# A change to a kernel

A Trainium2 kernel in Tile. Each change is traced through the code before it is run; then its result is given, and at the end why.

## The inputs

From the reference program:

~~~python
D_MODEL = 1024
BATCH = 1
SEQ = 1024
DEPTH = 1
GRID_W = 64
CTX_LEN = 256
NA_HEADS = 8
NA_DH = 64
NA_W = NA_HEADS * NA_DH
NA_KH = 8
NA_KW = 16
GDN_HEADS = 4
GDN_DK = 128
GDN_DV = 128
GDN_W = GDN_HEADS * GDN_DV
GDN_QKV_W = 2 * GDN_HEADS * GDN_DK + GDN_W
GDN_CHUNK = 64
CONV_K = 5
ROPE_AXIS_DIM = GDN_DK // 2
ROPE_BASE = 10000.0
EPS = 1e-6
MIX_W = NA_W + GDN_W
IN_WIDTHS = (NA_W, NA_W, NA_W, NA_W, GDN_QKV_W, GDN_W, 2 * GDN_HEADS, 2 * GDN_HEADS)
IN_DIM = sum(IN_WIDTHS)
IN_SPLITS = tuple(int(s) for s in np.cumsum(IN_WIDTHS)[:-1])
kernel_name = 'hybrid_natten_gdn_diffusion_block'
_drawn_inputs = setup_inputs
def setup_inputs(seed: int = 0) -> dict:
    key = jax.random.key(seed)
    ks = jax.random.split(key, 16)
    f32 = jnp.float32
    nrm = lambda kk, shape, s: jax.random.normal(kk, shape, f32) * s
    x = nrm(ks[0], (BATCH, SEQ, D_MODEL), 1.0)
    c = nrm(ks[1], (BATCH, D_MODEL), 1.0)
    ctx = nrm(ks[2], (BATCH, CTX_LEN, D_MODEL), 1.0)
    c_ctx = nrm(ks[3], (D_MODEL,), 1.0)
    w_ada = nrm(ks[4], (DEPTH, D_MODEL, 3 * D_MODEL), 0.5 * D_MODEL ** -0.5)
    b_ada = nrm(ks[5], (DEPTH, 3 * D_MODEL), 0.01)
    g_pre = 1.0 + nrm(ks[6], (DEPTH, D_MODEL), 0.02)
    g_post = 1.0 + nrm(ks[7], (DEPTH, D_MODEL), 0.02)
    w_in = nrm(ks[8], (DEPTH, D_MODEL, IN_DIM), D_MODEL ** -0.5)
    conv_w = nrm(ks[9], (DEPTH, CONV_K, GDN_QKV_W), CONV_K ** -0.5)
    rpb = nrm(ks[10], (DEPTH, NA_HEADS, 2 * NA_KH - 1, 2 * NA_KW - 1), 0.1)
    A_log = jnp.log(jax.random.uniform(ks[11], (DEPTH, 2, GDN_HEADS), f32, 1.0, 16.0))
    dt = jnp.exp(jax.random.uniform(ks[12], (DEPTH, 2, GDN_HEADS), f32,
                                    math.log(1e-3), math.log(1e-1)))
    dt_bias = dt + jnp.log(-jnp.expm1(-dt))
    gdn_norm_w = 1.0 + nrm(ks[13], (DEPTH, GDN_DV), 0.02)
    w_out = nrm(ks[14], (DEPTH, MIX_W, D_MODEL), MIX_W ** -0.5)
    return {'x': x, 'c': c, 'ctx': ctx, 'c_ctx': c_ctx, 'w_ada': w_ada, 'b_ada': b_ada,
            'g_pre': g_pre, 'g_post': g_post, 'w_in': w_in, 'conv_w': conv_w, 'rpb': rpb,
            'A_log': A_log, 'dt_bias': dt_bias, 'gdn_norm_w': gdn_norm_w, 'w_out': w_out}
def setup_inputs(seed=0):
    import zlib
    import numpy as np
    out = dict(_drawn_inputs(seed))
    spreads = {}
    factors = {'b_ada': 4.821, 'g_pre': 6.551, 'g_post': 8.0, 'rpb': 8.0, 'gdn_norm_w': 8.0}
    for name, (base, spread) in spreads.items():
        noise = np.random.default_rng([zlib.crc32(name.encode()), seed]).standard_normal(out[name].shape)
        drawn = base * np.exp(spread * noise) if base else spread * noise
        out[name] = jnp.asarray(drawn.astype(out[name].dtype))
    for name, factor in factors.items():
        out[name] = (out[name] * factor).astype(out[name].dtype)
    return out
~~~

## The kernel

This version passes the check below. Parts that the changes do not touch are left out, as marked.

~~~python
import math
from contextlib import ExitStack
import ml_dtypes
import numpy as np
import concourse.bass as bass
import concourse.tile as tile
from concourse import mybir
from concourse._compat import with_exitstack
F32 = mybir.dt.float32
F32R = mybir.dt.float32r
I32 = mybir.dt.int32
AF = mybir.ActivationFunctionType
ALU = mybir.AluOpType
AX = mybir.AxisListType
PSUM = bass.MemoryType.PSUM
DRAM = bass.MemoryType.DRAM
P = 128
D = 1024
S = 1024
CT = 256
KC = 8
EPS = 1e-6
NEG = -1.0e30
NCOLS = (24, 32, 32, 24)
KCOL0 = (0, 8, 24, 40)
GCOL0 = (8, 0, 0, 0)
CTYPE = (0, 1, 1, 2)
GW = 497
RPB_FRONT = 136
RPB_LEN = 136 + 3720 + 136
SKEW = RPB_LEN + 240
# ... lines 32 to 70 left out
MOFF = {}
# ... lines 72 to 76 left out
MTOT = _o
W_PARTS = ([((1288, 248), (4096, 16)), ((0, P), (512, P)), ((1024, 264),)]
           + [((c, P),) for c in [1536] + [P * j + o for j in range(1, 4) for o in (0, 512, 1536)]
              + [2048 + P * j for j in range(12)] + [3584 + P * j for j in range(4)]])
W_OFF = {}
# ... lines 82 to 85 left out
def by_partition(w):
    return w.reshape(KC, P, -1).transpose(1, 0, 2)
def layout_inputs(inp):
# ... lines 89 to 110 left out
    return {k: np.ascontiguousarray(v) for k, v in arrays.items()}
def bc(ap, shape):
    return ap.to_broadcast(shape)
W_ORDER = [0, 3, 1, 2, 4, 5, 6, 7]
class K:
    def __init__(self, tc, I, out, dbg=None):
        self.tc, self.nc, self.I, self.out = tc, tc.nc, I, out
        self.dbg = dbg or {}
        self.na_first = None
        self.gm = {}
        self.gate = self.after = None
    def order(self, r, before):
        self.tc.add_manual_dep(r.ins, before, mybir.DependencyInfo(mybir.DependencyClass.NoSync,
                               mybir.DependencyReason.DATA), reason="order on a queue")
    def load(self, dst, src, gate=None):
        r = self.nc.sync.dma_start(dst, src)
        self.last_load = r.ins.name
        gate = gate or self.gate
        if gate:
            self.order(r, gate)
    def dump(self, name, ap):
        if name in self.dbg:
            self.nc.sync.dma_start(self.dbg[name], ap)
    def rsqrt(self, pool, x, n, tag, eps):
        y = pool.tile([P, n], F32, name=f"rq_y_{tag}", tag=f"rq_y{n}")
        self.nc.gpsimd.tensor_scalar(y, x, eps, None, ALU.add)
        self.nc.gpsimd.tensor_tensor(y, y, bc(self.mhalf, [P, n]), ALU.pow)
        return y
    def setup(self, ctx):
        tc, nc, I = self.tc, self.nc, self.I
        self.cp = ctx.enter_context(tc.tile_pool(name="cp", bufs=1, side="left"))
        self.dp = ctx.enter_context(tc.tile_pool(name="dp", bufs=1, space=DRAM))
        cp = self.cp
        c128 = cp.tile([P, 3 * P + 2], F32, name="c128")
# ... lines 145 to 149 left out
        self.cols = cp.tile([P, 117], F32, name="cols")
        self.gg_dram = self.dp.tile([1, D], F32, name="gg_dram")
        self.nwh = cp.tile([P, 1], F32, name="nwh")
        self.ones = cp.tile([P, 1], F32, name="ones")
        nc.gpsimd.memset(self.ones, 1.0)
        self.mhalf = cp.tile([P, 1], F32, name="mhalf")
        nc.gpsimd.memset(self.mhalf, -0.5)
    def phase0(self):
        tc, nc, I = self.tc, self.nc, self.I
        cp = self.cp
        self.hh = self.hp.tile([P, KC, S], F32R, name="hh")
        self.hl = self.hp.tile([P, KC, S], F32R, name="hl")
        self.chh = self.hp.tile([P, KC, CT], F32R, name="chh")
        self.chl = self.hp.tile([P, KC, CT], F32R, name="chl")
        np_, vp, ps = self.np, self.vp, self.ps
        self.v_dram = self.dp.tile([4, 64, 4, 512], F32, name="v_dram")
        self.gates = np_.tile([P, 10, 16], F32, name="gates")
        self.vcx = np_.tile([P, 2, 512], F32, name="vcx")
        with tc.tile_pool(name="p0", bufs=1, side="right", reuse_waits="tile") as p0:
            vt = p0.tile([P, P], F32, name="vt")
            nc.sync.dma_start(vt[:117], I["vecs"])
            pv = ps.tile([P, 512], F32, name="pv", tag="ta", bufs=3)
# ... lines 172 to 175 left out
            th = p0.tile([P, 16], F32, name="th")
            sc = self.sc = self.np.tile([P, 8, 32], F32, name="sc")
# ... lines 178 to 182 left out
            ss = p0.tile([P, 4], F32, name="ss")
            raw = p0.tile([P, KC, 512], F32, name="raw")
            xt = {}
            g0, g1 = [2, 3, 4, 5], [6, 7, 8, 9]
            def chain(dst, src):
                self.load(dst, src)
                self.gate = self.last_load
            def load_x(t):
                x = p0.tile([P, D], F32, name=f"x{t}", tag="x", bufs=4)
                chain(x, I["x"][(t - 2) * P:(t - 1) * P, :])
                sq = p0.tile([P, D], F32, name=f"sq{t}", tag="sq", bufs=1)
                nc.scalar.activation(sq, x, AF.Square, accum_out=ss[:, t - 2:t - 1])
                xt[t] = x
            def norms(ts, rb, ss):
                n = len(ts)
                r = self.rsqrt(p0, ss, n, f"x{ts[0]}", D * EPS)
                rr = p0.tile([P, D], F32, name=f"rr{ts[0]}", tag="sq", bufs=1).rearrange("p (a b) -> p a b", b=P)
                nc.vector.tensor_scalar(rr[:, :n, :], bc(r[:, :n].unsqueeze(2), [P, n, P]), float(D) ** 0.5, None, ALU.mult)
                pt = ps.tile([P, 512], F32, name=f"prr{ts[0]}", tag="tb", bufs=2)
                for i in range(n):
                    nc.tensor.transpose(pt[:, i * P:(i + 1) * P], rr[:, i, :], self.ident)
                nc.scalar.copy(rb, pt[:, :n * P])
            def turn(t, k):
                tag, bufs = (("ta", 3), ("pj", 3))[k > 0]
                pt = ps.tile([P, 4, P], F32, name=f"pt{t}_{k}", tag=tag, bufs=bufs)
                for i in range(4):
                    nc.tensor.transpose(pt[:, i, :], xt[t][:, (k + i) * P:(k + i + 1) * P], self.ident)
                return pt
            def modulate(rw, hi, lo, k, w, rb, alt=True):
                m = hi.shape[-1]
                a, b = am[:, k, w:w + 1], ab[k // 2][:, 0, k % 2, w:w + 1]
                nc.vector.scalar_tensor_tensor(rw, rw, a, rb[:, :m], ALU.mult, ALU.mult)
                if k % 2 and alt:
                    nc.scalar.activation(rw, rw, AF.Identity, bias=b)
                    nc.scalar.copy(hi, rw)
                    nc.gpsimd.tensor_tensor(lo, rw, hi.bitcast(F32), ALU.subtract)
                else:
                    nc.scalar.activation(hi, rw, AF.Identity, bias=b)
                    nc.vector.scalar_tensor_tensor(lo, rw, b, hi.bitcast(F32), ALU.add, ALU.subtract)
# ... lines 222 to 225 left out
            rbt = lambda nm: p0.tile([P, 512], F32, name=f"rb{nm}", tag="rb", bufs=2)
            rb = rbt("a")
            am = p0.tile([P, 8, 2], F32, name="am")
            ab = []
            wt = {c: p0.tile([P, KC, 2 * P], F32R, name=f"wqk_{c}") for c in "hl"}
            wv = ([], [])
            wqk = [tuple([w[:, k, P * i:P * i + P] for k in range(KC)] for w in wt.values()) for i in range(2)]
            at = lambda nm, tag, b: ps.tile([P, 512], F32, name=nm, tag=tag, bufs=b)
# ... lines 234 to 236 left out
            def ada(q):
                par = at(f"par{q}", "tb", 2)
                for k2 in range(0, KC, 2):
                    wa = p0.tile([P, 2, 2, 256], F32, name=f"wada{q}{k2}", tag="wada", bufs=7)
# ... lines 241 to 254 left out
                rows = p0.tile([P, 512], F32, name=f"rows{q}", tag="rows", bufs=1)
# ... lines 256 to 261 left out
                abh = p0.tile([P, 2, 2, 2], F32, name=f"ab{q}")
# ... lines 263 to 271 left out
            def products(q):
                ks = range(2 * q, 2 * q + 2)
                for t in g0:
                    self.mm_tok(pvs[t][:, :264], wv, 0, 264, self.nat_tok(t - 2), ks)
                for i in range(2):
                    if i == 0 and q + 1 in (3,):
                        self.after = sels[q + 1]
                    self.mm_qk(pqk[i], wqk[i], i, 0, ks)
            def load_rows(src, nm, ss, tag, bufs):
                for i in range(src.shape[0] // P):
                    x = p0.tile([P, D], F32, name=f"xr{nm}{i}", tag=tag, bufs=bufs)
                    chain(x, src[i * P:i * P + P, :])
                    nc.scalar.activation(x, x, AF.Square, accum_out=ss[:, i:i + 1])
            def load_t(src, nm, tag, bufs, kk):
                r = []
                for k in range(0, KC, kk):
                    w = p0.tile([P, kk, D // kk], F32, name=f"xt{nm}{k}", tag=tag, bufs=bufs)
                    chain(w, src[:, k:k + kk, :])
                    r.extend(w[:, j, :] for j in range(kk))
                return r
            def gate_w(c0):
                w = [p0.tile([P, KC, P], F32, name=f"wg{c0}{c}", tag="wada", bufs=7).bitcast(F32R) for c in "hl"]
                for k in (0, 4):
                    self.load_w(self.wp, c0, P, f"gz{c0}{k}", load=chain, ks=range(k, k + 4), dst=[v[:, k:k + 4, :] for v in w])
                return [[v[:, k, :] for k in range(KC)] for v in w]
# ... lines 297 to 301 left out
            ss1, ssc = (p0.tile([P, n], F32, name=f"ss{n}_") for n in (4, 2))
# ... lines 303 to 340 left out
        self.g_dram = self.dp.tile([P, SKEW], F32, name="g_dram")
# ... lines 342 to 345 left out
        self.gate = None
    def res_gate(self, cv, ps, q):
        nc, I = self.nc, self.I
        n = 256 * q
        st = lambda nm: self.wp.tile([P, 512], F32, name=nm, tag="st", bufs=4)
        par = ps.tile([P, 512], F32, name=f"parg{q}", tag="ta", bufs=3)[:, :256]
# ... lines 352 to 360 left out
        rows = cv.tile([P, 256], F32, name=f"growg{q}", tag="grow", bufs=1)
# ... lines 362 to 366 left out
        pg = ps.tile([P, 512], F32, name=f"pg{q}", tag="ta", bufs=3)
# ... lines 368 to 371 left out
    def load_w(self, pool, c0, n, tag, bufs=(3, 4, 4), halves=2, load=None, ks=None, dst=None):
# ... lines 373 to 375 left out
        for k0 in [ks[0]] if ks else range(0, KC, kk):
            wt = lambda c, dt, nb: pool.tile([P, 528], dt, name=f"w{c}_{tag}_{k0}", tag=f"w{c}", bufs=nb)[
# ... lines 378 to 389 left out
    def mm_chan(self, ps, w, hh, hl, t0, n, perm=False, ks=range(KC)):
# ... lines 391 to 403 left out
    def mm_tok(self, ps, w, c0, n, xsel, ks=range(KC)):
        nc = self.nc
        his, los = w
        for k in ks:
            wh, wl = his[k][:, c0:c0 + n], los[k][:, c0:c0 + n]
            xh, xl = xsel(k)
            nc.tensor.matmul(ps, xh, wh, start=(k == 0), stop=False)
            nc.tensor.matmul(ps, xl, wh, start=False, stop=False)
            nc.tensor.matmul(ps, xh, wl, start=False, stop=(k == KC - 1))
    def nat_tok(self, t):
        return lambda k: (self.hh[:, k, t * P:(t + 1) * P], self.hl[:, k, t * P:(t + 1) * P])
    def ctx_tok(self, t):
        return lambda k: (self.chh[:, k, t * P:(t + 1) * P], self.chl[:, k, t * P:(t + 1) * P])
    def values(self, pool, w, n, tiles):
        for t in tiles:
            sel = self.nat_tok(t - 2) if t >= 2 else self.ctx_tok(t)
            pv = self.ps.tile([P, 512], F32, name=f"pv{t}_{n}", tag="pj", bufs=3)
            self.mm_tok(pv[:, :264], w, 0, 264, sel)
            self.values_out(t, n, pv)
    def values_out(self, t, n, pv):
        nc = self.nc
        m = 264 if n == 0 else 248
        if t >= 2:
            vt = self.wp.tile([P, 512], F32, name=f"vt{t}_{n}", tag="st", bufs=4)
# ... lines 428 to 435 left out
    def mm_qk(self, ps, w, i, gr, ks=range(KC)):
        if gr == 2:
            self.mm_chan(ps[:, :CT], w, self.chh, self.chl, 0, CT, ks=ks)
        elif i:
            self.mm_chan(ps, w, self.hh, self.hl, 512 * gr, 512, ks=ks)
        else:
            self.mm_chan(ps.rearrange("p (t a c) -> p t a c", t=4, a=8), w, self.hh, self.hl, 512 * gr, 512, perm=True,
                         ks=ks)
    def qk_out(self, p, i, gr, src):
# ... lines 445 to 447 left out
        hi, lo = (self.wp.tile([P, 512], F32R, name=f"s{c}_{'qk'[i]}{p}{gr}", tag="st", bufs=4)[:, :n] for c in "hl")
# ... lines 449 to 456 left out
    def na_proj(self, ap, ps, pairs):
        for p in pairs:
            for i in range(2):
                w = self.load_w(self.wp, 512 * i + P * p, P, f"n{'qk'[i]}{p}")
                for gr in (2, 0, 1)[1 - i:]:
                    pq = ps.tile([P, 512], F32, name=f"p{'qk'[i]}{p}_{gr}", tag="pj", bufs=3)
                    self.mm_qk(pq, w, i, gr)
                    self.qk_out(p, i, gr, pq)
                    yield
            yield from self.gate_proj(ap, ps, p, 1536 + P * p)
    def gate_proj(self, ap, ps, j, c0, w=None):
        nc = self.nc
        w = w or self.load_w(self.wp, c0, P, f"gz{j}")
        for gr in range(2):
            pz = ps.tile([P, 512], F32, name=f"pz{j}_{gr}", tag="pj", bufs=3)
            self.mm_chan(pz, w, self.hh, self.hl, 512 * gr, 512)
            z = self.wp.tile([P, 512], F32, name=f"st_z{j}{gr}", tag="st", bufs=4)
            nc.scalar.activation(z, pz, AF.Tanh, scale=0.5)
            nc.vector.scalar_tensor_tensor(z, z, 1.0, pz, ALU.add, ALU.mult)
            nc.sync.dma_start(self.z_dram[P * j:P * j + P, 512 * gr:512 * gr + 512], z)
            yield
    def na_load(self, na, p):
        nc = self.nc
        if p % 2 == 0:
            na = self.pf
        qk = []
        for hh in range(2):
            r0 = P * p + 64 * hh
            kk = na.tile([P, S + CT], F32, name=f"kk{p}_{hh}", tag=f"kk{hh}")
            for i in range(2):
                self.load(kk[64 * i:64 * i + 64], self.qk_dram[i, r0:r0 + 64, S:])
            qs = []
            for i, c in enumerate("hl"):
                q = na.tile([P, S], F32, name=f"q{c}{p}_{hh}", tag=f"q{c}{hh}")
                for j in range(2):
                    self.load(q[64 * j:64 * j + 64], self.qk_dram[i, r0:r0 + 64, :S])
                qs.append(q)
            qk.append((tuple(q.bitcast(F32R) for q in qs), kk.bitcast(F32R)))
        gd = self.g_dram[:, :]
        gts = []
        for hh in range(2):
            gt = na.tile([P, GW], F32, name=f"gt{p}_{hh}", tag=f"gt{hh}")
            base = RPB_FRONT + (2 * p + hh) * 465 + 3 * 31 + 7
            self.load(gt, bass.AP(gd.tensor, gd.offset + base, [[SKEW, P], [1, GW]]))
            gts.append(gt)
        vv = na.tile([P, 2 * S], F32, name=f"vv{p}", tag="vv").rearrange("p (t n d) -> p t n d", t=4, n=4)
        vd = self.v_dram.rearrange("n c r d -> (c r) n d")
        for ct in range(4):
            c0, n = 4 * KCOL0[ct], 4 * NCOLS[ct]
            self.load(vv[:n, ct], vd[c0:c0 + n, :, P * p:P * p + P])
        return qk, gts, vv
    def pe(self, r):
        if self.last_pe:
            self.order(r, self.last_pe)
        self.last_pe = r.ins.name
    def na_attn(self, na, ps):
        nc = self.nc
        def load(p):
            qk, gts, vv = self.na_pairs.pop(p) if p in self.na_pairs else self.na_load(na, p)
            self.na_first = self.na_first or self.last_load
            zs = na.tile([P, S], F32, name=f"zs{p}", tag="zs", bufs=1)
            self.load(zs, self.z_dram[P * p:P * p + P, :])
            self.na_last = self.last_load
            return qk, gts, vv, zs
        self.gms, self.gmi = [self.nw.tile([P, 640], F32, name=f"gm{i}") for i in range(3)], 0
# ... lines 522 to 527 left out
        def values(j):
            p, rt, ct = units[j]
            if ct == 0:
                po[p, rt] = ps.tile([P, 4, P], F32, name=f"po{p}_{rt}", tag="po", bufs=1)
# ... lines 532 to 535 left out
            rs = self.nw.tile([P, 8], F32, name=f"rs{p}_{rt}", tag="rs", bufs=2)
            nc.vector.tensor_scalar(rs, sums[p, rt].rearrange("p a b -> p (a b)"), 2.0, None, ALU.mult)
            nc.vector.reciprocal(rs, rs)
            rb[j] = self.nw.tile([P, 640], F32, name=f"rb{p}_{rt}", tag="pt", bufs=3)[:, :512].rearrange(
                "p (a b) -> p a b", a=8)
            nc.gpsimd.tensor_copy(rb[j], bc(rs.unsqueeze(2), [P, 8, 64]))
        def end(j):
            p, rt, _ = units[j]
            pt = ps.tile([P, 512], F32, name=f"prt{p}_{rt}", tag="po", bufs=1)
# ... lines 545 to 554 left out
            if p == 2:
                self.clock += 4
                w = [self.pf.tile([P, n], F32, name=f"early_{t}", tag=t)[:, :D]
# ... lines 558 to 563 left out
        for i in range(2 * len(units) + 3):
            if i < 2 * len(units):
                j, hh = divmod(i, 2)
                p, rt, ct = units[j]
                if (ct, hh) == (0, 0):
                    sums[p, rt] = self.nw.tile([P, 4, 2], F32, name=f"sums{p}_{rt}", tag="sums", bufs=2)
                scores[i] = self.na_scores(ps, p, rt, ct, hh, pairs[p], sums[p, rt])
                if p < 3 and (rt, ct, hh) == (0, 2, 0):
                    self.gate = self.scan_loads if p == 0 else None
                    pairs[p + 1] = load(p + 1)
                    self.gate = None
            if i >= 3 and i % 2:
                values((i - 3) // 2)
            yield
            if 1 <= i <= 2 * len(units):
                turned[divmod(i - 1, 2)] = self.na_turn(ps, *scores.pop(i - 1))
            if i >= 4 and i % 8 == 2:
                end((i - 4) // 2)
            self.split_piece(1, 2)
            yield
    def split_w(self, k, hi, lo):
        self.wo[k] = (hi.bitcast(F32R), lo.bitcast(F32R))
        self.split_later(self.I["w_out"][k * P:(k + 1) * P, :], hi, lo)
    def split_later(self, src, hi, lo):
        self.pieces.extend((src[:, o:o + 512], hi[:, o:o + 512], lo[:, o:o + 512]) for o in (0, 512))
        self.load_pieces()
    def load_pieces(self):
        while self.pieces and len(self.staged) < 2:
            src, hi, lo = self.pieces.pop(0)
            self.nraw += 1
            raw = self.g3.tile([P, 512], F32, name=f"raw{self.nraw}", tag="wor", bufs=2)
            self.load(raw, src, self.na_last)
            self.staged.append((self.clock, raw, hi, lo))
    def split_piece(self, n=1, wait=0):
        nc = self.nc
        self.clock += 1
        for _ in range(n):
            if not self.staged or self.clock - self.staged[0][0] < wait:
                return
            _, raw, hi, lo = self.staged.pop(0)
            self.order(nc.scalar.copy(hi.bitcast(F32R), raw), self.last_exp)
            nc.gpsimd.tensor_tensor(lo.bitcast(F32R), raw, hi, ALU.subtract)
            self.load_pieces()
    def split_m(self, k, z):
        nc = self.nc
        if k == 3:
            w = self.g3.tile([P, 18, P], F32, name=f"m{k}", tag="kq", bufs=2).rearrange("p t c -> p (t c)")
            hi, lo = w[:, :D], w[:, D:2 * D]
        else:
            hi, lo = (self.g3.tile([P, 10, P], F32, name=f"m{c}{k}", tag="kt", bufs=2).rearrange("p t c -> p (t c)")[:, :D]
                      for c in "hl")
        nc.scalar.copy(hi.bitcast(F32R), z)
        nc.vector.tensor_tensor(lo.bitcast(F32R), z, hi, ALU.subtract)
        self.ms[k] = (hi.bitcast(F32R), lo.bitcast(F32R))
    def na_scores(self, ps, p, rt, ct, hh, pair, sums):
        nc = self.nc
        u = 4 * rt + ct
        nco = NCOLS[ct]
        n, m = 12 * nco, 4 * nco
        mo = MOFF[(rt, CTYPE[ct])]
        gt = pair[1][hh]
        gv = bass.AP(gt.tensor, gt[:, (4 * (1 - rt)) * 31 + GCOL0[ct]:].offset,
                     [list(gt.ap[0]), [4 * 31, 3], [1, nco], [31, 4]])
        if ct != 2:
            self.gm[hh] = self.gms[self.gmi % 3]
            self.gmi += 1
            r = nc.gpsimd.tensor_tensor(self.gm[hh][:, 384 - n:384].rearrange("p (n c r) -> p n c r", c=nco, r=4), gv,
                                    self.mk[:, mo:mo + n].rearrange("p (n c r) -> p n c r", c=nco, r=4), ALU.add)
            self.last_gm = r.ins.name
        gm = self.gm[hh]
        sc = ps.tile([P, 1024], F32, name=f"sc{p}_{u}_{hh}", tag="sc", bufs=1)
        pl, pc = sc[:, :512], sc[:, 512:768]
        qs, kk = pair[0][hh]
        for i, a in enumerate(qs):
            self.pe(nc.tensor.matmul(pc, a[:, u * P:(u + 1) * P], kk[:, S:S + CT], start=(i == 0), stop=(i == 1)))
        kv = kk[:, 256 * rt:256 * rt + 768].rearrange("p (n f) -> p n f", f=256)[:, :, 4 * KCOL0[ct]:4 * KCOL0[ct] + m]
        for i, a in enumerate(qs):
            self.pe(nc.tensor.matmul(pl[:, 512 - n:].rearrange("p (n f) -> p n f", f=m), a[:, u * P:(u + 1) * P], kv,
                                     start=(i == 0), stop=(i == 1)))
        nm = self.nw.tile([P, 1], F32, name=f"nm{p}_{u}_{hh}", tag="nm", bufs=4)
        pt = self.nw.tile([P, 640], F32, name=f"pt{p}_{u}_{hh}", tag="pt", bufs=3)
        nc.vector.tensor_tensor_reduce(pt[:, 384 - n:], sc[:, 512 - n:768], gm[:, 384 - n:], -1.0, 3.0e38, ALU.add, ALU.min, nm)
        self.last_exp = nc.scalar.activation(pt[:, 384 - n:], pt[:, 384 - n:], AF.Exp, bias=nm, scale=-1.0,
                                             accum_out=sums[:, ct, hh:hh + 1]).ins.name
        return f"{p}_{u}_{hh}", m, pt
    def na_turn(self, ps, nm, m, pt):
        nc = self.nc
        pc = ps.tile([P, 256], F32, name=f"tc{nm}", tag="tc", bufs=1)
        pl = ps.tile([P, 384], F32, name=f"tr{nm}", tag="tr", bufs=1)
        for cc in range(2):
            self.pe(nc.tensor.transpose(pc[:, cc * P:(cc + 1) * P], pt[:, 384 + cc * P:384 + (cc + 1) * P], self.ident))
        tcx = self.nw.tile([P, 2, P], F32, name=f"tcx{nm}", tag="tcx", bufs=3)
# ... lines 656 to 659 left out
        tl = self.nw.tile([P, 384], F32, name=f"tl{nm}", tag="tl", bufs=3)
# ... lines 661 to 676 left out
    def phase2(self):
        tc, nc, I = self.tc, self.nc, self.I
        ps = self.ps
        with tc.tile_pool(name="cv", bufs=1, side="right", reuse_waits="tile") as cv:
            self.yd = {}
            rope = cv.tile([P, 1536], F32, name="rope")
            nc.sync.dma_start(rope, I["rope"])
            self.ssq = self.cp.tile([P, 4, 8], F32, name="ssq")
            self.fill, self.ready = self.projections(cv), []
            kq, conv, toks = {}, {}, {}
            def step(h, c):
# ... lines 688 to 702 left out
                else:
                    for t0 in (0, 2, 6):
                        n = 2 if t0 == 0 else 4
                        pt = ps.tile([P, 4, P], F32, name=f"vtp{h}_{t0}", tag="tb", bufs=2)
                        for t in range(t0, t0 + n):
                            nc.tensor.transpose(pt[:, t - t0, :], conv["V"][:, self.col(t):self.col(t) + P], self.ident)
                        vs = self.wp.tile([P, 512], F32, name=f"vs{h}_{t0}", tag="st", bufs=4).rearrange("p (t c) -> p t c", t=4)
# ... lines 710 to 712 left out
            for h in range(4):
# ... lines 714 to 719 left out
                if h > 1:
                    blocks = self.inv_groups((h - 2,), lambda nm, n: cv.tile([P, n], F32, name=nm, tag=nm[:2]))
# ... lines 722 to 727 left out
    def projections(self, pool):
        for h in range(1, 4):
            yield from self.gate_proj(pool, self.ps, 4 + h, 3584 + P * h)
        yield from self.na_proj(pool, self.ps, [1])
        w = self.load_w(self.wp, [(1024, 264)], 264, "nv0", halves=4)
        for t in range(2, 12, 2):
            self.values(pool, w, 0, [t % 10, t % 10 + 1])
            yield
        self.ready.append(True)
        yield from self.na_proj(pool, self.ps, [2, 3])
    def conv(self, cv, ps, chunk, tag, has_ctx):
        nc = self.nc
        w = self.load_w(self.wp, 2048 + P * chunk, P, f"g{tag}")
        xp = cv.tile([P, 1286], F32, name=f"xp_{tag}", tag="xp", bufs=2)
        acc = cv.tile([P, 1282], F32, name=f"acc_{tag}", tag="acc", bufs=3)
# ... lines 743 to 747 left out
        if has_ctx:
            pc = ps.tile([P, 512], F32, name=f"gpc_{tag}", tag="pj", bufs=3)
            self.mm_chan(pc[:, :CT], w, self.chh, self.chl, 0, CT)
            nc.scalar.copy(xp[:, 2:258], pc[:, :CT])
        for gr in range(2):
            pl = ps.tile([P, 512], F32, name=f"gpl_{tag}{gr}", tag="pj", bufs=3)
# ... lines 754 to 764 left out
    def col(t):
        return t * P if t < 2 else t * P + 2
    def qk_tok(self, cv, ps, h, qa, ka, rope):
        nc, col = self.nc, self.col
        toks = []
        for which, acc in ((1, qa), (0, ka)):
            groups = ((2, 4), (6, 4)) if which else ((0, 2), (2, 4), (6, 4))
            first, m = groups[0][0], 10 - 2 * which
            ss = self.ssq[:, h, :] if which else cv.tile([P, m], F32, name=f"ss{h}", tag="ss", bufs=2)
            pts = []
            for t0, n in groups:
                pt = ps.tile([P, 4, P], F32, name=f"tp{h}_{which}_{t0}", tag="ta", bufs=3)
                for t in range(t0, t0 + n):
                    nc.tensor.transpose(pt[:, t - t0, :], acc[:, col(t):col(t) + P], self.ident)
                tok = cv.tile([P, 4, P], F32, name=f"tok{h}_{which}_{t0}", tag="tok", bufs=6)
                if which:
                    nc.scalar.copy(tok, pt)
                for t in range(n):
                    sq = cv.tile([P, P], F32, name=f"sq{h}_{which}{t0 + t}", tag="sq", bufs=1)
# ... lines 784 to 787 left out
            for t0, n, pt, tok in pts:
# ... lines 789 to 791 left out
                if t0:
                    rot = cv.tile([P, 4, P], F32, name=f"rot{h}_{which}{t0}", tag="sr", bufs=2)
# ... lines 794 to 803 left out
    def qk_back(self, cv, ps, h, toks):
        nc = self.nc
        kq = cv.tile([P, 18, P], F32, name=f"kq{h}", tag="kq", bufs=1)
        for which, t0, n, tok in toks[2:] + toks[:2]:
            pb = ps.tile([P, 4, P], F32, name=f"tb{h}_{which}_{t0}", tag="tb", bufs=2)
# ... lines 809 to 816 left out
    def gate_prep(self, vp, ps):
        tc, nc, I = self.tc, self.nc, self.I
        gt = self.gates
        T = lambda nm, pool=vp: pool.tile([P, 4, 2, 10], F32, name=nm)
        cp = self.cp
        gv = lambda lo: gt[:, :, lo:lo + 8].rearrange("p t (d h) -> p h d t", d=2)
        sm = vp.tile([P, 2, 4, 2], F32, name="sm")
# ... lines 824 to 848 left out
        ea = vp.tile([P, 4, 2], F32, name="ea")
        nc.scalar.activation(ea, sm[:, 0], AF.Exp)
        nc.vector.scalar_tensor_tensor(v8(g), v8(y), -1.0, b8(ea), ALU.mult, ALU.mult)
        pg = ps.tile([P, 512], F32, name="pgc", tag="ta", bufs=3)
# ... lines 853 to 865 left out
        pgt = ps.tile([P, 512], F32, name="pgt", tag="ta", bufs=3)
        nc.tensor.transpose(pgt[:80, :P], fl(gc), self.ident)
        gct = vp.tile([P, P], F32, name="gct", tag="sq")[:80]
        nc.vector.tensor_copy(gct, pgt[:80, :P])
        self.gc_dram = self.dp.tile([80, P], F32, name="gc_dram")
        nc.sync.dma_start(self.gc_dram, gct)
    def delta_front(self, g3, ps, h, kq):
        nc = self.nc
        gcd = self.gc_dram[:, :]
        for t0 in range(0, 10, 2):
            em = g3.tile([P, 2, 2, P], F32, name=f"em{h}_{t0}", tag="em", bufs=5)
# ... lines 877 to 883 left out
            pk = ps.tile([P, 2, 2, P], F32, name=f"pk{h}_{t0}", tag="ta", bufs=3)
# ... lines 885 to 890 left out
            pm = g3.tile([P, 2, 2, P], F32, name=f"pm{h}_{t0}", tag="pm", bufs=2)
            qe = g3.tile([P, 2, 2, P], F32, name=f"qe{h}_{t0}", tag="qe", bufs=2) if t0 else None
# ... lines 893 to 907 left out
    def inv_load(self, g, ab):
        nc = self.nc
        n = min(120, 320 - 120 * g)
        nc.sync.dma_start(ab[:n], self.ab_dram[120 * g:120 * g + n])
        ab = ab[:n].rearrange("p (a b) -> p a b", a=32)
        return ab
    def inv_groups(self, gs, tile):
        abs_ = [self.inv_load(g, tile(f"ab{g}", S)) for g in gs]
        vbs = [tile(f"vb{g}", S) for g in gs]
        tb = tile(f"tb{gs[0]}", 256 * len(gs))
        yield
        yield from self.inv_blocks(gs, abs_, vbs, [tb[:, 256 * i:256 * i + 256] for i in range(len(gs))])
    def inv_blocks(self, gs, abs_, vbs, tbs):
# ... lines 921 to 938 left out
        for g, vb in zip(gs, vbs):
            self.yd[g] = self.dp.tile([vb.shape[0], 32, 32], F32, name=f"yd{g}")
            nc.sync.dma_start(self.yd[g], vb)
    def inv_merge(self, g3, ps, h):
        nc = self.nc
        pm = []
        for d in range(2):
            pool, tag = (g3, f"pm{d}") if h % 2 else (self.pf, f"kk{d}")
            pm.append(pool.tile([P, 10, P], F32, name=f"pmf{h}_{d}", tag=tag))
            nc.sync.dma_start(pm[d][0:96], self.pm_dram[h][0:96, d])
        vl = g3.tile([P, S], F32, name=f"vl{h}", tag="vl", bufs=1)
        nc.gpsimd.memset(vl, 0.0)
        vd, ld = (g3.tile([P, 2, 10, 32], F32, name=f"{c}d{h}", tag=f"{c}d", bufs=1) for c in "vl")
        for b in range(4):
            g, i = divmod(8 * h + 2 * b, 12)
            nc.sync.dma_start(vl[32 * b:32 * b + 20], self.yd[g][10 * i:10 * i + 20].rearrange("t j i -> t (j i)"))
        tm = [g3.tile([P, 10, P], F32, name=f"tm{h}_{d}", tag="tm", bufs=3) for d in range(2)]
        xo = g3.tile([P, 10, 64], F32, name=f"xo{h}", tag="xo", bufs=1)
        for w in tm:
            nc.gpsimd.memset(w, 0.0)
        nc.gpsimd.memset(xo, 0.0)
        yield
        vx = g3.tile([P, 1280], F32, name=f"vx{h}", tag="z2", bufs=1)[:, :S]
        flat = lambda w: w.rearrange("p d t c -> p (d t c)")
        nc.vector.transpose(vx, vl)
        nc.vector.transpose(flat(vd), vx.rearrange("p (j s) -> p s j", s=32)[:, :20])
        nc.vector.transpose(flat(ld), flat(vd))
        for b in range(4):
            sl = slice(32 * b, 32 * b + 32)
            cp = nc.scalar.copy
            cp(tm[0][sl, :, sl], vd[sl, 0])
            cp(tm[1][sl, :, sl], ld[sl, 1])
            cs = slice(32 * (b % 2), 32 * (b % 2) + 32)
            nc.scalar.copy(xo[sl, :, cs], ld[sl, 0] if b < 2 else vd[sl, 1])
        zt = g3.tile([P, 2, 10, 32], F32, name=f"zt{h}", tag="zt", bufs=1)
        for d in range(2):
            pz = ps.tile([P, 10, 32], F32, name=f"tz{h}_{d}", tag="ta", bufs=3)
            for t in range(10):
                for b in (0, 2):
                    s1, s2 = slice(32 * b, 32 * b + 32), slice(32 * b + 32, 32 * b + 64)
                    nc.tensor.matmul(pz[s2, t, :], pm[d][s1, t, s2], ld[s1, d, t, :], start=True, stop=True,
                                     tile_position=(32 * b, 32 * b + 32))
            for b in (0, 2):
                s2 = slice(32 * b + 32, 32 * b + 64)
                nc.scalar.copy(zt[s2, d], pz[s2])
        yield
        for d in range(2):
            pu = ps.tile([P, 10, 32], F32, name=f"tu{h}_{d}", tag="tb", bufs=2)
            where = [(r, r + c - 1) for r in (1, 3) for c in (0, 1) if (r, c) != ((3, 1), (1, 0))[d]]
            for t in range(10):
                for r, c in where:
                    s2, sc = slice(32 * r, 32 * r + 32), slice(32 * c, 32 * c + 32)
                    a, b = (zt, vd) if c < r else (vd, zt)
                    nc.tensor.matmul(pu[sc, t, :], a[s2, d, t, :], b[s2, d, t, :], start=True, stop=True,
                                     tile_position=(32 * r, 32 * c))
            for r, c in where:
                sc, so = slice(32 * c, 32 * c + 32), slice(32 * (c ^ 1), 32 * (c ^ 1) + 32)
                dst = tm[d][sc, :, so] if (c < r) == (d == 0) else xo[sc, :, 32:64] if c < r else xo[sc, :, 0:32]
                nc.vector.tensor_scalar(dst, pu[sc], -1.0, None, ALU.mult)
        yield
        z2 = g3.tile([P, 2, 10, 64], F32, name=f"z2{h}", tag="z2", bufs=1)
        A, B = slice(0, 64), slice(64, 128)
        parts = [(d, t0, 5) for d in range(2) for t0 in (0, 5)]
        for d, t0, n in parts:
            pz = ps.tile([P, 8, 64], F32, name=f"tz2{h}_{d}{t0}", tag="ta", bufs=3)
            for t in range(n):
                lo = xo[A, t0 + t, :] if d == 0 else tm[1][A, t0 + t, A]
                nc.tensor.matmul(pz[B, t, :], pm[d][A, t0 + t, B], lo, start=True, stop=True, tile_position=(0, 64))
            nc.scalar.copy(z2[B, d, t0:t0 + n], pz[B, :n])
        yield
        for t0 in (0, 5):
            pus = [ps.tile([P, 8, 64], F32, name=f"tu2{h}_{d}{t0}", tag="tb", bufs=2) for d in range(2)]
            for t in range(5):
                nc.tensor.matmul(pus[0][A, t, :], z2[B, 0, t0 + t, :], tm[0][B, t0 + t, B], start=True, stop=True,
                                 tile_position=(64, 0))
                nc.tensor.matmul(pus[1][B, t, :], xo[B, t0 + t, :], z2[B, 1, t0 + t, :], start=True, stop=True,
                                 tile_position=(64, 64))
            nc.vector.tensor_scalar(tm[0][A, t0:t0 + 5, B], pus[0][A, :5], -1.0, None, ALU.mult)
            nc.vector.tensor_scalar(tm[1][B, t0:t0 + 5, A], pus[1][B, :5], -1.0, None, ALU.mult)
        yield
        for d in range(2):
            nc.sync.dma_start(self.tm_dram[h][:, d], tm[d])
    def delta_load(self, g3, h):
        nc = self.nc
        tl = lambda nm, n, b: g3.tile([P, n, P], F32, name=f"{nm}{h}", tag=nm, bufs=b)
        kq, v, kt_, tm, qe = tl("kq", 18, 2), tl("v", 10, 2), tl("kt", 10, 2), tl("tm", 20, 2), tl("qe", 16, 1)
        for i, (dst, src) in enumerate(((tm, self.tm_dram[h]), (v, self.vt_dram[h]), (kt_, self.kt_dram[h]),
                                        (kq, self.kq_dram[h]), (qe, self.qe_dram[h]))):
            if h or i >= 4:
                self.gate = self.na_first
            self.load(dst, src)
        self.gate = None
        if h == 0:
            self.scan_loads = self.last_load
            self.rho = self.rsqrt(self.cp, self.ssq.rearrange("p h t -> p (h t)"), 32, "rho", 4 * EPS)
            self.rho2 = self.cp.tile([P, 32], F32, name="rho2")
            nc.gpsimd.tensor_tensor(self.rho2, self.rho, self.rho, ALU.mult)
        return kq, v, kt_, *(w.rearrange("p (d t) c -> p d t c", d=2) for w in (tm, qe))
    def delta_scan(self, g3, ps):
        ends = iter(())
# ... lines 1039 to 1041 left out
        for h in range(4):
            ops, st, seen = nxt, [None, None], set()
            o = g3.tile([P, 8, P], F32, name=f"o{h}", tag="o", bufs=2)
            self.ovar = g3.tile([P, 8], F32, name=f"ovar{h}", tag="ovar", bufs=2)
            chain = [ps.tile([P, 512], F32, name=f"pa{h}_{d}", tag=f"pa{d}", bufs=1)[:, :P] for d in range(2)]
            for i in range(10):
                if i == 3 and h < 3:
                    nxt = self.delta_load(g3, h + 1)
                if (h, i) == (3, 1):
                    w = [g3.tile([P, n, P], F32, name=f"early_{t}", tag=t, bufs=2).rearrange("p t c -> p (t c)")
# ... lines 1052 to 1060 left out
    def delta_step(self, g3, ps, h, i, ts, ops, st, chain, o, seen, ends):
        nc = self.nc
        kq, v, kt_, tm, qe = ops
# ... lines 1064 to 1067 left out
        for d, t, pa in dirs:
            if i < 9:
                kd.append(g3.tile([P, P], F32, name=f"kd{nm[d]}", tag="kdt", bufs=3))
# ... lines 1071 to 1074 left out
            if d:
                vb = g3.tile([P, P], F32, name=f"vb{nm[d]}", tag="vbt", bufs=2)
# ... lines 1077 to 1079 left out
            if i:
                self.pe(nc.tensor.matmul(pa, kq[:, t, :], st[d], start=True, stop=True))
                y.append(g3.tile([P, P], F32, name=f"y{nm[d]}", tag="yt", bufs=2))
# ... lines 1083 to 1085 left out
        def by_queries():
            for (d, t, pa), s in zip(dirs, old):
                self.pe(nc.tensor.matmul(po[:, d, 0, :], kq[:, t + 8, :], s, start=True, stop=True))
# ... lines 1089 to 1093 left out
        if i == 2:
            next(ends, None)
            po = self.po = ps.tile([P, 2, 2, P], F32, name=f"pos{h}", tag="os", bufs=1)
        for d, t, pa in dirs:
            self.pe(nc.tensor.matmul(pa, tm[:, d, t, :], y[d], start=True, stop=True))
            vn.append(g3.tile([P, P], F32, name=f"vn{nm[d]}", tag="vnt", bufs=4))
# ... lines 1100 to 1106 left out
        if i < 9:
            for d, t, pa in dirs:
                self.pe(nc.tensor.matmul(pa, kd[d], vn[d], start=True, stop=True))
                sn = g3.tile([P, P], F32, name=f"s{nm[d]}", tag=f"st{d}", bufs=3)
# ... lines 1111 to 1131 left out
    def squares(self, g3, h, o, ts):
        for t in ts:
            sq = g3.tile([P, P], F32, name=f"osq{h}_{t}", tag="osq", bufs=1)
            self.nc.scalar.activation(sq, o[:, t, :], AF.Square, accum_out=self.ovar[:, t:t + 1])
    def delta_end(self, g3, ps, h, o):
        nc = self.nc
        zg = g3.tile([P, S], F32, name=f"zg{h}", tag="zg", bufs=1)
# ... lines 1139 to 1147 left out
        for gr in range(2):
# ... lines 1149 to 1151 left out
            pt = ps.tile([P, 4, P], F32, name=f"ot{h}_{gr}", tag="os", bufs=1)
# ... lines 1153 to 1165 left out
    def phase4(self, p4, ps, last):
        nc, I = self.nc, self.I
        g3 = self.g3
        tl = lambda c, k: p4.tile([P, D], F32, name=f"{c}{k}")
        gt = lambda tag, n: g3.tile([P, n, P], F32, name=f"fin{tag}", tag=tag, bufs=2).rearrange("p t c -> p (t c)")
# ... lines 1171 to 1173 left out
        raws = self.pf.tile([P, 2 * S], F32, name="mr", tag="vv")
        raws = [raws[:, :D], raws[:, D:]] + [p4.tile([P, D], F32, name=f"mr{i}") for i in range(2)]
# ... lines 1176 to 1182 left out
        def split_in():
            for i, k in enumerate(ms):
                raw = raws[i % 4]
                mh, ml = (tl(c, k).bitcast(F32R) for c in ("mh", "ml"))
                self.order(nc.scalar.copy(mh, raw), self.last_exp)
                nc.vector.tensor_tensor(ml, raw, mh.bitcast(F32), ALU.subtract)
                self.ms[k] = (mh, ml)
                if i + 4 < len(ms):
                    load_m(i + 4)
                yield
        tags = ["sc", "sc", "tc", "tr", "po", "pa0", "pa1", "os"]
        xs = []
        def products(py, t, n, ks):
            tt, nn = slice(t * P, (t + 1) * P), slice(512 * n, 512 * n + 512)
            for k in ks:
                (mh, ml), (wh, wl) = self.ms[k], self.wo[k]
                nc.tensor.matmul(py, mh[:, tt], wh[:, nn], start=(k == W_ORDER[0]), stop=False)
                nc.tensor.matmul(py, ml[:, tt], wh[:, nn], start=False, stop=False)
                nc.tensor.matmul(py, mh[:, tt], wl[:, nn], start=False, stop=(k == W_ORDER[-1]))
        for tg in range(0, 8, 4):
            tns = [(t, n) for t in range(tg, tg + 4) for n in range(2)]
            pys = {}
            def new(tn, tag):
                t, n = tn
                if tag != "sc":
                    pys[tn] = ps.tile([P, 512], F32, name=f"py{t}_{n}", tag=tag, bufs=1)
                elif n == 0:
                    w = ps.tile([P, 1024], F32, name=f"py{t}", tag=tag, bufs=1)
                    pys[t, 0], pys[t, 1] = w[:, :512], w[:, 512:]
            rest = W_ORDER
            if tg == 0:
# ... lines 1214 to 1219 left out
                for i, k in enumerate(W_ORDER[:6]):
# ... lines 1221 to 1225 left out
                    if i == 3:
                        self.split_w(7, g3.tile([P, 8, P], F32, name="wh7", tag="o", bufs=2).rearrange(
# ... lines 1228 to 1231 left out
                ggb = g3.tile([P, D], F32, name="ggb", tag="zg", bufs=1)
# ... lines 1233 to 1238 left out
                w = g3.tile([P, 16, P], F32, name="finx", tag="qe", bufs=1).rearrange("p t c -> p (t c)")
# ... lines 1240 to 1249 left out
    def out_tile(self, p4, t, py, ggb, x, y):
        nc, I = self.nc, self.I
        nc.sync.dma_start(x, I["x"][t * P:(t + 1) * P, :])
        ss = p4.tile([P, 2], F32, name=f"yss{t}", tag="yss", bufs=2)
# ... lines 1254 to 1257 left out
        v = p4.tile([P, 1], F32, name=f"yv{t}", tag="yv", bufs=2)
# ... lines 1259 to 1264 left out
    def phase_a2(self):
        tc, ps = self.tc, self.ps
        with tc.tile_pool(name="a2", bufs=1, side="right", reuse_waits="tile") as ap:
            ready = self.ready
            buf = lambda nm, tag, n: self.pf.tile([P, n], F32, name=f"{nm}_{tag}", tag=tag)
            def blocks():
                vv = buf("ab", "vv", 2 * S)
                yield from self.inv_groups((2,), lambda nm, n: buf("tb2", "qh0", n) if n < S else vv[:, :S] if "ab" in nm
                                           else vv[:, S:])
                self.mk = self.pf.tile([P, MTOT], mybir.dt.bfloat16, name="mk")
                self.load(self.mk, self.I["masks"])
                while len(ready) < 4:
                    yield
                self.na_pairs = {0: self.na_load(None, 0)}
                yield
            def merges():
                for h in range(4):
                    while (8 * h + 7) // 12 not in self.yd:
                        yield
                    yield from self.inv_merge(ap, ps, h)
                    ready.append(h)
                    yield
# ... lines 1287 to 1289 left out
            for _ in range(3):
                next(pr)
            for _ in pr:
                for i, (g, r) in enumerate(zip(gens, (3, 3))):
                    credit[i] += r
                    while credit[i] > 0:
                        if i:
                            with tc.high_priority(offset=200):
# ... lines 1298 to 1308 left out
    def phase_b(self):
        tc = self.tc
        g3 = self.g3
        self.wo, self.ms, self.pieces, self.staged, self.clock, self.nraw = {}, {}, [], [], 0, 0
        self.last_pe = None
        with tc.tile_pool(name="bs", bufs=1, space=PSUM, reuse_waits="tile") as ps:
            sc = self.delta_scan(g3, ps)
            with tc.tile_pool(name="nw", bufs=1, side="left", reuse_waits="tile") as self.nw, \
                 tc.tile_pool(name="na", bufs=1, side="right", reuse_waits="tile") as na:
# ... lines 1318 to 1322 left out
            with tc.tile_pool(name="p4", bufs=1, side="right", reuse_waits="tile") as p4:
                self.phase4(p4, ps, sc)
    def run(self):
        tc = self.tc
        with ExitStack() as ctx:
            self.setup(ctx)
            dt = lambda nm, shape: self.dp.tile(shape, F32, name=nm)
# ... lines 1330 to 1335 left out
            self.qk_dram = self.dp.tile([2, 512, S + S + CT], F32, name="qk_dram")
# ... lines 1337 to 1339 left out
            with tc.tile_pool(name="np", bufs=1, side="right", reuse_waits="tile") as self.np, ExitStack() as fx:
                with tc.tile_pool(name="wp", bufs=1, side="left", reuse_waits="tile") as self.wp, \
                     tc.tile_pool(name="hp", bufs=1, side="left", reuse_waits="tile") as self.hp, \
                     tc.tile_pool(name="as", bufs=1, space=PSUM, reuse_waits="tile") as self.ps:
                    with tc.tile_pool(name="vp", bufs=1, side="right", reuse_waits="tile") as self.vp:
                        self.phase0()
                    self.phase2()
                    self.pf = fx.enter_context(tc.tile_pool(name="pf", bufs=1, side="right", reuse_waits="tile"))
                    self.phase_a2()
                with tc.tile_pool(name="g3", bufs=1, side="left", reuse_waits="tile") as self.g3:
                    self.phase_b()
@with_exitstack
def hybrid_kernel(ctx, tc, I, out, dbg=None):
    K(tc, I, out, dbg).run()
def kernel(**inputs):
    import concourse.bacc as bacc
    from concourse.bass_utils import run_bass_kernel_spmd
    nc = bacc.Bacc("TRN2", target_bir_lowering=False, num_devices=1)
    arrays = layout_inputs(inputs)
    I = {k: nc.dram_tensor(f"in_{k}", v.shape, mybir.dt.from_np(v.dtype), kind="ExternalInput").ap()
         for k, v in arrays.items()}
    out = nc.dram_tensor("out_y", (S, D), F32, kind="ExternalOutput").ap()
    with tile.TileContext(nc, schedule_with_timeline_sim=True) as tc:
        hybrid_kernel(tc, I, out)
    r = run_bass_kernel_spmd(nc, [{f"in_{k}": v for k, v in arrays.items()}], core_ids=[0])
    return r.results[0]["out_y"].reshape(1, S, D)
~~~

## The check

Each version is built for the chip and then run in the instruction-level simulator with its race detector on. The run must end, and the outputs must be finite and agree with the reference within bounds. A version can fail by a data race, a semaphore race, a deadlock, NaN or inf, wrong values, a read of memory that it has not written, or a refusal by the build. The simulator fills memory that was never written with NaN and refuses most reads of bytes that still belong to an earlier tile. Tile gives a tile its slot at its first write; tiles of one tag take their slots in the order in which the code first writes them, while other ready work may be reordered; a deadlock over slots is found when the kernel is built. The race detector takes semaphore waits and drains, with what follows from them, as order. Queue order serves between TensorE's matmuls and transposes, except in the row-tile case below; on another engine it does not order a compute instruction's write after an earlier compute instruction's read, whatever the distance. It also counts as data races, when nothing orders them, two engines on one PSUM bank and 32-partition quadrant, reads included; two matmuls from different row tiles of one tiling mode into one bank and quadrant; and two Pool instructions in which different Q7 cores both read or both write the same 16 partitions, the cores being counted from each operand's start partition. A wait on an engine's compute instruction covers its earlier compute instructions. Most reads of SBUF or PSUM bytes last written under another tensor's name are refused, padding included.

## Change 1, to the kernel above

~~~diff
--- before.py
+++ after.py
@@ -111,6 +111,7 @@
     return {k: np.ascontiguousarray(v) for k, v in arrays.items()}
 def bc(ap, shape):
     return ap.to_broadcast(shape)
+MERGES = "0l 0t 1l 0z 0u 1t 0w 2l 0e 1z 1u 2t 1w 3l 1e 2z 2u 3t 2w 2e 3z 3u 3w 3e"
 W_ORDER = [0, 3, 1, 2, 4, 5, 6, 7]
 class K:
     def __init__(self, tc, I, out, dbg=None):
@@ -569,7 +570,7 @@
                     sums[p, rt] = self.nw.tile([P, 4, 2], F32, name=f"sums{p}_{rt}", tag="sums", bufs=2)
                 scores[i] = self.na_scores(ps, p, rt, ct, hh, pairs[p], sums[p, rt])
                 if p < 3 and (rt, ct, hh) == (0, 2, 0):
-                    self.gate = self.scan_loads if p == 0 else None
+                    self.gate = self.scan_loads
                     pairs[p + 1] = load(p + 1)
                     self.gate = None
             if i >= 3 and i % 2:
@@ -946,30 +947,30 @@
             pool, tag = (g3, f"pm{d}") if h % 2 else (self.pf, f"kk{d}")
             pm.append(pool.tile([P, 10, P], F32, name=f"pmf{h}_{d}", tag=tag))
             nc.sync.dma_start(pm[d][0:96], self.pm_dram[h][0:96, d])
-        vl = g3.tile([P, S], F32, name=f"vl{h}", tag="vl", bufs=1)
-        nc.gpsimd.memset(vl, 0.0)
-        vd, ld = (g3.tile([P, 2, 10, 32], F32, name=f"{c}d{h}", tag=f"{c}d", bufs=1) for c in "vl")
+        if h == 0:
+            self.vls = [self.pf.tile([P, S], F32, name=f"vl{i}", tag=f"q{c}") for i, c in enumerate(("l0", "h1"))]
+            self.tms = [g3.tile([P, 10, P], F32, name=f"tm{i}") for i in range(3)]
+            self.xo = g3.tile([P, 10, 64], F32, name="xo")
+            for w in (*self.vls, *self.tms, self.xo):
+                nc.gpsimd.memset(w, 0.0)
+        vl = self.vls[h % 2]
         for b in range(4):
             g, i = divmod(8 * h + 2 * b, 12)
             nc.sync.dma_start(vl[32 * b:32 * b + 20], self.yd[g][10 * i:10 * i + 20].rearrange("t j i -> t (j i)"))
-        tm = [g3.tile([P, 10, P], F32, name=f"tm{h}_{d}", tag="tm", bufs=3) for d in range(2)]
-        xo = g3.tile([P, 10, 64], F32, name=f"xo{h}", tag="xo", bufs=1)
-        for w in tm:
-            nc.gpsimd.memset(w, 0.0)
-        nc.gpsimd.memset(xo, 0.0)
+        vd, ld = (g3.tile([P, 2, 10, 32], F32, name=f"{c}d{h}", tag=f"{c}d", bufs=2) for c in "vl")
+        xo = self.xo
+        tm = [self.tms[h % 2], self.tms[2]]
         yield
-        vx = g3.tile([P, 1280], F32, name=f"vx{h}", tag="z2", bufs=1)[:, :S]
+        vx = self.pf.tile([P, S], F32, name=f"vx{h}", tag="ql1")
         flat = lambda w: w.rearrange("p d t c -> p (d t c)")
         nc.vector.transpose(vx, vl)
         nc.vector.transpose(flat(vd), vx.rearrange("p (j s) -> p s j", s=32)[:, :20])
         nc.vector.transpose(flat(ld), flat(vd))
+        cp = nc.scalar.copy
         for b in range(4):
             sl = slice(32 * b, 32 * b + 32)
-            cp = nc.scalar.copy
             cp(tm[0][sl, :, sl], vd[sl, 0])
-            cp(tm[1][sl, :, sl], ld[sl, 1])
-            cs = slice(32 * (b % 2), 32 * (b % 2) + 32)
-            nc.scalar.copy(xo[sl, :, cs], ld[sl, 0] if b < 2 else vd[sl, 1])
+        yield
         zt = g3.tile([P, 2, 10, 32], F32, name=f"zt{h}", tag="zt", bufs=1)
         for d in range(2):
             pz = ps.tile([P, 10, 32], F32, name=f"tz{h}_{d}", tag="ta", bufs=3)
@@ -981,6 +982,11 @@
             for b in (0, 2):
                 s2 = slice(32 * b + 32, 32 * b + 64)
                 nc.scalar.copy(zt[s2, d], pz[s2])
+        for b in range(4):
+            sl = slice(32 * b, 32 * b + 32)
+            cs = slice(32 * (b % 2), 32 * (b % 2) + 32)
+            cp(xo[sl, :, cs], ld[sl, 0] if b < 2 else vd[sl, 1])
+            nc.gpsimd.tensor_copy(tm[1][sl, :, sl], ld[sl, 1])
         yield
         for d in range(2):
             pu = ps.tile([P, 10, 32], F32, name=f"tu{h}_{d}", tag="tb", bufs=2)
@@ -1015,9 +1021,9 @@
                                  tile_position=(64, 64))
             nc.vector.tensor_scalar(tm[0][A, t0:t0 + 5, B], pus[0][A, :5], -1.0, None, ALU.mult)
             nc.vector.tensor_scalar(tm[1][B, t0:t0 + 5, A], pus[1][B, :5], -1.0, None, ALU.mult)
-        yield
         for d in range(2):
             nc.sync.dma_start(self.tm_dram[h][:, d], tm[d])
+        yield
     def delta_load(self, g3, h):
         nc = self.nc
         tl = lambda nm, n, b: g3.tile([P, n, P], F32, name=f"{nm}{h}", tag=nm, bufs=b)
@@ -1028,8 +1034,8 @@
                 self.gate = self.na_first
             self.load(dst, src)
         self.gate = None
+        self.scan_loads = self.last_load
         if h == 0:
-            self.scan_loads = self.last_load
             self.rho = self.rsqrt(self.cp, self.ssq.rearrange("p h t -> p (h t)"), 32, "rho", 4 * EPS)
             self.rho2 = self.cp.tile([P, 32], F32, name="rho2")
             nc.gpsimd.tensor_tensor(self.rho2, self.rho, self.rho, ALU.mult)
@@ -1278,11 +1284,14 @@
                 self.na_pairs = {0: self.na_load(None, 0)}
                 yield
             def merges():
-                for h in range(4):
-                    while (8 * h + 7) // 12 not in self.yd:
+                heads = [self.inv_merge(ap, ps, h) for h in range(4)]
+                for c in MERGES.split():
+                    h = int(c[0])
+                    while c[1:] == "l" and (8 * h + 7) // 12 not in self.yd:
                         yield
-                    yield from self.inv_merge(ap, ps, h)
-                    ready.append(h)
+                    next(heads[h])
+                    if c[1:] == "e":
+                        ready.append(h)
                     yield
             pr, gens = self.fill, (blocks(), merges())
             credit = [0.0, 0.0]
~~~

### Trace

1. The hunks, in order.
- a. `MERGES`: an order of 24 steps, six per head (l, t, z, u, w, e).
- b. `na_attn`: `self.gate = self.scan_loads` for every p below 3; NoSync edges on the sync queue.
- c. `inv_merge` head: `vls` (2 tiles, pool `pf`, tags `ql0`, `qh1`), `tms` (3 tiles) and `xo` become persistent, zeroed once; `vd`, `ld` go to bufs=2; `vx` moves to `pf` tag `ql1`; one more `yield`.
- d. The `xo` and `tm[1]` diagonal copies move behind the `zt` stage; the `tm[1]` copy goes to `nc.gpsimd.tensor_copy`.
- e. The stores to `tm_dram` move before the last `yield`.
- f. `delta_load`: `scan_loads` is set for every h.
- g. `merges`: four generators stepped by `MERGES`.

2. Steps against yields. The generator yields after the loads (l), transposes (t), `zt` (z), `pu` (u), `z2` (w) and stores (e): six yields. `MERGES` holds l, t, z, u, w, e once per head in that order, so no `StopIteration`. `ready` reaches 4 at `3e`; `blocks` fills `self.yd[2]` before it waits on `ready`, and `2l` needs key 23 // 12 = 1, `3l` key 31 // 12 = 2. No Python loop hangs.

3. Slots of `pf`. Can `na_load(0)` get `ql0`, `qh1`, `ql1`, `kk0`, `kk1`?
- `vl0` is last read at `2t`, `vl1` at `3t`; `vx{h}` is written and read inside step t; all are traced before `na_load`, which follows `3e`.
- `pmf0` (`kk{d}`) is last read at `0w`, and `2l` follows. `pmf1` (`pm{d}`) is last read at `1w`, and `3l` follows.
- `tb2` uses `qh0`, untouched. All new `pf` tiles are [P, S], the size of the tags.

4. Slots of `vd`, `ld`, `zt`, `z2`, PSUM. `vd0` is last read at `0u` (position 5), `vd2` first written at `2t` (12); `vd1` last read `1u` (11), `vd3` written `3t` (18). `zt` is written at z and read at u: 0z 0u, 1z 1u, 2z 2u, 3z 3u, never crossed. `z2`: 0w 0e, 1w 1e, 2w 2e, 3w 3e, likewise. `pz`, `pu`, `pus` open and close inside one step. No slot cycle. Pool `a2` loses `vl` (4096 B) and gains 2 × 2560 B; the total cannot be formed, and the growth is small.

5. Contents of the persistent tiles.
- `vl`: rows 32b..32b+20 are rewritten per head; rows 32b+20..32b+32 keep the zeros. `2l` (8) overwrites `vls[0]` after `0t` (2); `3l` (14) overwrites `vls[1]` after `1t` (6).
- `tm[0]` = `tms[h % 2]`: `2t` (12) follows the store at `0e` (9); `3t` (18) follows `1e` (15).
- `tm[1]` = `tms[2]`: `1z` (10) after `0e` (9), `2z` (16) after `1e` (15), `3z` (21) after `2e` (20).
- `xo`: read at w and e of head h, rewritten at z of h+1, after e.
- Stale blocks? For d=0, `where` = (1,0), (1,1), (3,2): `tm[0][0:32, 32:64]`, `xo[32:64, 0:32]`, `tm[0][64:96, 96:128]`. For d=1, (1,1), (3,2), (3,3): `tm[1][32:64, 0:32]`, `xo[64:96, 32:64]`, `tm[1][96:128, 64:96]`. Every head writes the same blocks before reading them; `tm[1][A, t, A]` reads the block [0:32, 32:64], which nobody writes and stays zero. The [B, A] block of `tm[1]` is rewritten at e before the store. Values are unchanged, and each byte is written under its own name by the memset.
- Within z the matmuls read only `pm` and `ld`, so the later copies are not needed there; first readers of `xo`, `tm[1]` are at w.

6. Gates (b, f). A load of pair p+1 is queued behind the last load of the most recently traced `delta_load`, which is traced earlier. Can that load wait on attention? Its `qe` tile (bufs=1) waits for the scan of the head before. `delta_load(h+1)` is traced at i == 3 of head h, so steps 3..9 of scan h are traced later. If pair p+1 is traced in that window, its loads wait until scan h ends. Scan h uses PSUM tags `pa{d}`, `os`; attention uses `sc`, `tc`, `tr`, `po`. TensorE is chained through `self.pe` in trace order: the matmuls of pair p+1 come about 13 iterations later and must be traced after the end of scan h, or the chain closes a cycle (pair p+1 scores, then scan h steps, then `qe` release, then the load). The interleave of the two generators is left out (`phase_b`). In the old code the pair loads share the sync queue with the same `qe` load, but for p above 0 no NoSync edge ties them to it. The question stays open; the printed lines show no cycle.

7. The new Pool copies: `nc.gpsimd.tensor_copy(tm[1][sl, :, sl], ld[sl, 1])`. Both operands are SBUF, fp32, same start partition: legal. Four run in a row, starting at partitions 0, 32, 64, 96, with 32 partitions each.
- Counted from each operand's start, each copy puts partitions start..start+15 on core 0 and the next 16 on core 1. The four copies touch disjoint partitions, so they do not conflict with each other.
- Against the memset: `memset(tms[2])` starts at 0 and writes partitions 32..47 with core 2. The copy for b=1 writes partitions 32..47 with core 0. Different cores write the same 16 partitions, here even the same bytes. The Trainium skill, GPSIMD Engine Reference, warns that consecutive Pool instructions are no barrier between cores and that a wait on the producer's semaphore is needed.

8. Is the memset ordered before those copies? The memsets run in the order `vl0`, `vl1`, `tm0`, `tm1`, `tm2`, `xo`.
- The copy reads `ld0`, from the VectorE transposes of `vl0`, whose DMAs wait on the memset of `vl0`. That wait covers only the first memset, if Pool keeps the traced order. So the data chain does not order `tm2`.
- `cp(tm[0]...)` and `cp(xo...)` on ScalarE wait on memsets, but Pool waits on neither ScalarE instruction.
- The pair is a write after write on one tile with overlapping bytes for every b, a dependency that Tile tracks and for which it emits the semaphore waits; a same-engine wait on the `tm2` memset before the b=0 copy covers all four copies. That is the closing order.
- Head to head: the copies of h+1 use the same cores on the same partitions as those of h, and wait on the store at e, which follows them.
- `ld` is read by no other Pool instruction. The `xo` memset touches another tile, so no shared bytes exist with the copies, but for b=1 to 3 different cores still write the same 16 partitions.

9. Cross-engine writes. ScalarE rewrites `xo` after TensorE reads, Pool rewrites `tm[1]` after the store DMA and the matmul reads, DMA rewrites `vl` after `nc.vector.transpose`: all are write after read on one tile, in trace order as in step 5, ordered by Tile's dependency tracking. PSUM accesses are unchanged apart from interleaving; live tiles hold separate banks.

10. Weighing. No fault is certain. The riskiest new access is the Pool copy into `tm[1][32:64]` by core 0 after the full-width memset by core 2; it is closed by the write-after-write dependency on `tms[2]` from `nc.gpsimd.memset(w, 0.0)`, and would show as a data race if that wait were missing. Second is a build deadlock through the new gate, which depends on lines left out. The forecast is a pass.

Verdict before the run: it passes the check (chance of passing: 66 in 100).

### Result

The version passed the check. It also gave the right result on a Trainium2 chip.

## Why change 1 passed

A near version deadlocked:

~~~text
DeadlockException: Deadlock detected!
Tile qh0_1_5281 (needed by I-5282, InstDMACopy from kernel.py::126) is waiting for a slot of tag 'qh1' of pool 'pf' (bufs=1); all of that tag's slots are held by vl1_4388.
Tile vx3_5306 (needed by I-5307, InstStreamTranspose from kernel.py::965) is waiting for a slot of tag 'ql1' of pool 'pf' (bufs=1); all of that tag's slots are held by ql0_1_5284.
Tile qe1_5998 (needed by I-6003, InstDMACopy from kernel.py::126) is waiting for a slot of tag 'qe' of pool 'g3' (bufs=1); all of that tag's slots are held by qe0_5741.
[cut]
~~~

From that version to this one:

~~~diff
--- before.py
+++ after.py
@@ -112,4 +112,5 @@
 def bc(ap, shape):
     return ap.to_broadcast(shape)
+MERGES = "0l 0t 1l 0z 0u 1t 0w 2l 0e 1z 1u 2t 1w 3l 1e 2z 2u 3t 2w 2e 3z 3u 3w 3e"
 W_ORDER = [0, 3, 1, 2, 4, 5, 6, 7]
 class K:
@@ -970,4 +971,5 @@
             sl = slice(32 * b, 32 * b + 32)
             cp(tm[0][sl, :, sl], vd[sl, 0])
+        yield
         zt = g3.tile([P, 2, 10, 32], F32, name=f"zt{h}", tag="zt", bufs=1)
         for d in range(2):
@@ -1020,7 +1022,7 @@
             nc.vector.tensor_scalar(tm[0][A, t0:t0 + 5, B], pus[0][A, :5], -1.0, None, ALU.mult)
             nc.vector.tensor_scalar(tm[1][B, t0:t0 + 5, A], pus[1][B, :5], -1.0, None, ALU.mult)
-        yield
         for d in range(2):
             nc.sync.dma_start(self.tm_dram[h][:, d], tm[d])
+        yield
     def delta_load(self, g3, h):
         nc = self.nc
@@ -1283,9 +1285,12 @@
                 yield
             def merges():
-                for h in range(4):
-                    while (8 * h + 7) // 12 not in self.yd:
+                heads = [self.inv_merge(ap, ps, h) for h in range(4)]
+                for c in MERGES.split():
+                    h = int(c[0])
+                    while c[1:] == "l" and (8 * h + 7) // 12 not in self.yd:
                         yield
-                    yield from self.inv_merge(ap, ps, h)
-                    ready.append(h)
+                    next(heads[h])
+                    if c[1:] == "e":
+                        ready.append(h)
                     yield
             pr, gens = self.fill, (blocks(), merges())
~~~

`self.ready` has two writers: `projections` runs `self.ready.append(True)`, and `merges` appends each head. So `while len(ready) < 4` in `blocks` can end after three heads, and `self.na_load(None, 0)` is then traced while head 3 is unfinished. It claims, among others, the `pf` tags `kk0`, `kk1`, `ql0`, `ql1` and `qh1`, one slot each. The message names `qh1` and `ql1`. By the code, no such cycle forms when every merge access to those tags is traced before the third `ready.append(h)`.

`MERGES` keeps this order. `3l` (position 14), `3t` (18) and `2w` (19) precede `2e` (20). The steps 3z to 3e touch no `pf` tile, since odd heads take `pm{d}` from `ap`.

The near version ran `yield from self.inv_merge(ap, ps, h)` head by head, so `na_load` came before head 3's transpose (I-5282 before I-5307). `qh0_1` waits for `qh1`, held by `vl1` until that transpose reads it. The transpose writes `vx3`, which waits for `ql1`. `ql0_1` holds that slot until the score matmuls, which also need `qh0_1`. That closes the cycle; the `qe1` line is likely downstream of it.

The original kernel also ran head by head, but kept `vl` and `vx` outside `pf`, so head 3 used no `pf` tag.

The trace in hindsight. The pass was reached partly by a wrong cause. Step 2, "`ready` reaches 4 at `3e`", is false: with the `True` from `projections` it can reach 4 at `2e` (position 20). Step 3, the deciding step, repeats it: "`na_load`, which follows `3e`". Its conclusion holds only because `3t` (18) and `2w` (19) precede `2e`, a margin the trace never tested. Step 10 therefore ranked the Pool copy first and missed the slot cycle. Step 6 rested on left-out `phase_b` lines; the successful build settles that the gate closes no cycle. Step 8 assumed a Pool-to-Pool wait from Tile; the race detector reported no race there.

To carry over. When a change moves tiles into single-slot tags that a later stage also claims, find every writer of the counter that releases that stage (here both `append` calls on `ready`). Then check that the last access to each borrowed tag is traced before the earliest release.
